# A change to a kernel

A Trainium2 kernel in raw Bass. Each change is traced through the code before it is run; then its result is given, and at the end why.

## The inputs

From the reference program:

~~~python
D_MODEL = 1024
BATCH = 1
SEQ = 512
DEPTH = 2
CHUNK = 64
Q_BLOCK = 128
NORM_EPS = 1e-6
ROPE_THETA = 500000.0
A_HEADS = 8
A_KV_HEADS = 2
A_HEAD_DIM = 64
IDX_HEADS = 4
IDX_DIM = 64
TOPK_MAX = 256
ROT_DIM = A_HEAD_DIM // 4
B_HEADS = 8
B_HEAD_DIM = 64
B_LEFT_CHUNKS = 8
B_MAX_REL = 128
C_HEADS = 4
C_HEAD_DIM = 128
C_CONV = 4
A_WIDTH = A_HEADS * A_HEAD_DIM
A_KV_WIDTH = A_KV_HEADS * A_HEAD_DIM
B_WIDTH = B_HEADS * B_HEAD_DIM
C_WIDTH = C_HEADS * C_HEAD_DIM
BRANCH_WIDTH = 512
N_BRANCH = 3
IN_SPLITS = (A_WIDTH, A_KV_WIDTH, A_KV_WIDTH, IDX_HEADS * IDX_DIM, IDX_DIM, IDX_HEADS, A_WIDTH,
             B_WIDTH, B_WIDTH, B_WIDTH, B_WIDTH,
             C_WIDTH, C_WIDTH, C_WIDTH, C_HEADS, C_HEADS, C_WIDTH, C_WIDTH,
             N_BRANCH * D_MODEL)
IN_WIDTH = sum(IN_SPLITS)
kernel_name = 'hybrid_dsa_chunkattn_mlstm_block'
_drawn_inputs = setup_inputs
def setup_inputs(seed: int = 0) -> dict:
    key = jax.random.key(seed)
    ks = jax.random.split(key, 13)
    f32 = jnp.float32
    x = jax.random.normal(ks[0], (BATCH, SEQ, D_MODEL), f32)
    norm_g = 1.0 + 0.01 * jax.random.normal(ks[1], (DEPTH, D_MODEL), f32)
    w_in = jax.random.normal(ks[2], (DEPTH, D_MODEL, IN_WIDTH), f32) * D_MODEL ** -0.5
    b_in = 0.01 * jax.random.normal(ks[3], (DEPTH, IN_WIDTH), f32)
    f_bias = jax.random.uniform(ks[4], (DEPTH, C_HEADS), f32, 3.0, 6.0)
    conv_w = jax.random.normal(ks[5], (DEPTH, C_CONV, 2 * C_WIDTH), f32) * C_CONV ** -0.5
    conv_b = 0.01 * jax.random.normal(ks[6], (DEPTH, 2 * C_WIDTH), f32)
    rel_bias = 0.1 * jax.random.normal(ks[7], (DEPTH, B_HEADS, 2 * B_MAX_REL + 1), f32)
    c_norm_w = 1.0 + 0.01 * jax.random.normal(ks[8], (DEPTH, C_WIDTH), f32)
    w_branch = jax.random.normal(ks[9], (DEPTH, N_BRANCH, BRANCH_WIDTH, D_MODEL), f32) * BRANCH_WIDTH ** -0.5
    w_out = jax.random.normal(ks[10], (DEPTH, D_MODEL, D_MODEL), f32) * D_MODEL ** -0.5
    final_g = 1.0 + 0.01 * jax.random.normal(ks[11], (D_MODEL,), f32)
    return {'x': x, 'norm_g': norm_g, 'w_in': w_in, 'b_in': b_in, 'f_bias': f_bias, 'conv_w': conv_w,
            'conv_b': conv_b, 'rel_bias': rel_bias, 'c_norm_w': c_norm_w, 'w_branch': w_branch,
            'w_out': w_out, 'final_g': final_g}
def setup_inputs(seed=0):
    import zlib
    import numpy as np
    out = dict(_drawn_inputs(seed))
    spreads = {}
    factors = {'norm_g': 4.762, 'conv_b': 8.0, 'rel_bias': 8.0, 'c_norm_w': 8.0, 'final_g': 5.656}
    for name, (base, spread) in spreads.items():
        noise = np.random.default_rng([zlib.crc32(name.encode()), seed]).standard_normal(out[name].shape)
        drawn = base * np.exp(spread * noise) if base else spread * noise
        out[name] = __import__('jax').numpy.asarray(drawn.astype(out[name].dtype))
    for name, factor in factors.items():
        out[name] = (out[name] * factor).astype(out[name].dtype)
    return out
~~~

## The kernel

This version passes the check below. Parts that the changes do not touch are left out, as marked.

~~~python
from contextlib import ExitStack
import concourse.bass as bass
from concourse import mybir
F32 = mybir.dt.float32
F32R = mybir.dt.float32r
BF16 = mybir.dt.bfloat16
ALU = mybir.AluOpType
ACT = mybir.ActivationFunctionType
P = 128
DEPTH, SEQ, D = 2, 512, 1024
NT = SEQ // P
DC = D // P
HEADS, HD = 8, 64
IDX_HEADS = 4
TOPK = 128
CH = 4
BR = 4
EPS = 1e-6
NEG = -1.0e30
INADMISSIBLE = -1.0e38
TAKEN = -3.0e38
U_IQ, U_IK, U_AK, U_AV, U_AQ = 0, 2, 3, 4, 5
U_BQ, U_BK, U_BV, U_CQ, U_CK, U_CV, U_AZ, U_BZ, U_CO, U_CZ = 9, 13, 17, 21, 25, 29, 33, 37, 41, 45
PROJ = 49
MIX = DC * 6
UNITS = PROJ + MIX + DC
LOADS = PROJ + MIX // 2 + DC
U_OUT = PROJ + MIX
PASSES = 3 * DC
XG_UNITS = 3
RAW_X = (4, 3)
FREE = 1
LATE = 7 * P
SPLIT = 5 * P
HALF = SEQ // 2
WHOLE = DC - 2
WARM = 13
SLOTS = 2
RAW = 4
PIECE = 2
ROW_I, ROW_IW, ROW_F = HD, HD + 4, 96
C_GATE = PROJ
C_NORM, C_CONVB, C_CONVW, C_CNORM, C_FBIAS, PCOLS = C_GATE + 24, C_GATE + 32, C_GATE + 40, C_GATE + 72, C_GATE + 76, C_GATE + 81
C_SWAP = C_FBIAS + 1
K_ID, K_CHUNK, K_CAUSAL, K_COS, K_SIN, KCOLS, K_SEL = 0, 128, 256, 384, 896, 1408, 1408
INDEX_AT = {U_AK + 7: 2, U_AK + 11: 3}
STACKS_A = {5: ("ak_hi",), 9: ("ak_lo", "aq_hi"), 10: ("aq_lo",)}
CUT = ("cut", None)
ROUNDS = {U_AK + n: 4 if n == 10 else 2 for n in range(4, 12)}
TWICE = (11, 13, 15, 17, 19, 21)
STACK_AT = {}
# ... lines 52 to 57 left out
CONV_AT = {u: c for c, u in enumerate((22, 23, 24, 26, 27, 28, 30, 31))}
ROWS_AT = {25: (1, 2), 29: (3, 4), 32: (5,)}
# ... lines 60 to 62 left out
    def push(n):
        seq.append(CUT)
        if n is not None:
            seq.append(("scores", n))
        flying.append(n)
        mlstm = any(m is not None and m >= 64 for m in flying[-4:])
        for back, kind in ((1, "exp"), (2, "turn_p"), (3, "values")) if mlstm else ((2, "exp"), (3, "turn_p"), (4, "values")):
            if len(flying) >= back and flying[-back] is not None:
                seq.append((kind, flying[-back]))
    def flush():
        for _ in range(3):
            push(None)
        flying.clear()
    def units(a, b):
        seq.extend(("unit", u) for u in range(a, b))
    def index(t):
        for h in range(IDX_HEADS):
            seq.extend((CUT, ("index", (t, h))))
    def topk(t, a=0, b=TOPK // 8):
        seq.append(("topk", (t, a, b)))
# ... lines 83 to 222 left out
SEQUENCES = [schedule(l) for l in range(DEPTH)]
SEQUENCE = SEQUENCES[-1]
def order(*kinds):
    steps = [s for s in SEQUENCE if s[0] in kinds]
    return {s: n for n, s in enumerate(steps)}, len(steps)
SCORE_USE, SCORE_USES = order("index", "scores")
SCORE_STEPS = sorted(SCORE_USE, key=SCORE_USE.get)
def by_mask(step):
    return step[0] == "scores" and step[1] < 64
def freed(l, use):
    own = [u for u in range(use % 2, SCORE_USES, 2) if not by_mask(SCORE_STEPS[u])]
    return l * len(own) + sum(u <= use for u in own)
SPARE_USE, SPARE_USES = order("turn_iw", "turn_v", "z_a", "z_b", "turn_c", "out_gate")
SPARE_USES += 2
ITEMS = 80
GROUPS = 24
ROPE, ROPES = order("rope")
STACK_HI, STACKS = order("iq_hi", "ik_hi", "ak_hi", "aq_hi", "bq_hi", "bk_hi")
STACK_LO, _ = order("iq_lo", "ik_lo", "ak_lo", "aq_lo", "bq_lo", "bk_lo")
DVE_STEPS = 250
def item(n):
    if n < 32:
        return "a", n % HEADS, n // HEADS
    if n < 64:
        return "b", (n - 32) // NT, n % NT
    return "c", (n - 64) // NT, n % NT
def group(n):
    return (n // 4, n % 4, 4) if n < 64 else (n // 2 - 16, n % 2, 2)
def evacs(l, n):
    return l * PROJ + n + 1
def slot_of(l, u):
    return (l * UNITS + u) % SLOTS
def raw_of(l, u):
    return (l * UNITS + u) % RAW
def build(nc, x_in, x_tok_in, w_full, w_mix, params_in, rel_in, gains_in, consts_in, out, x_kept):
    ctx = ExitStack()
    with ctx:
        cursor = [(nc.sbuf_base + 63) // 64 * 64]
        def at(name, shape, dt, offset):
            return nc.alloc_sbuf_tensor_at(name, shape, dt, offset=offset)
        def region(size):
            a = cursor[0]
            cursor[0] += (size + 31) // 32 * 32
            assert cursor[0] <= nc.sbuf_usable_end, cursor[0]
            return a
        def sb(name, shape, dt=F32):
            size = mybir.dt.size(dt)
            for s in shape[1:]:
                size *= s
            return at(name, shape, dt, region(size))
        ROW = SEQ * 4
        r0 = region(DC * ROW)
        xT = at("xT", [P, DC, SEQ], F32, r0)
# ... lines 276 to 320 left out
        MASK_AT = {1: 0, 2: 256, 3: 640}
# ... lines 322 to 325 left out
        SUM_AT = [0, 512, 896, 1152]
        TILE_AT = [0, 128, 384, 768]
        BLOCKS = [(TILE_AT[t] + s * P, SUM_AT[s] + (t - s) * P) for t in range(NT) for s in range(t + 1)]
# ... lines 329 to 332 left out
        ones = sb("ones", [P, SEQ])
# ... lines 334 to 336 left out
        par = sb("par", [P, PCOLS])
# ... lines 338 to 343 left out
        norm = sb("norm", [P, SEQ])
# ... lines 345 to 358 left out
        row_sum = sb("row_sum", [P, 8])
        row_inv = sb("row_inv", [P, 4])
        floor_t = sb("floor_t", [P, NT, CH])
        tok = sb("tok", [P, NT])
# ... lines 363 to 367 left out
        def psum(name):
            return ctx.enter_context(nc.psum_tensor(name, [P, SEQ], F32))
# ... lines 370 to 373 left out
        spare = psum("spare")
        def sem(name):
            return ctx.enter_context(nc.semaphore(name))
# ... lines 377 to 383 left out
        sq_ready, mean_ready, std_ready = sem("sq_ready"), sem("mean_ready"), sem("std_ready")
        hf_ready, h_hi_ready, h_even, h_odd = sem("hf_ready"), sem("h_hi_ready"), sem("h_even"), sem("h_odd")
        tok_ready, spread_ready = sem("tok_ready"), sem("spread_ready")
        spare_full, spare_free = sem("spare_full"), sem("spare_free")
# ... lines 388 to 411 left out
        h_full = [pad[:, 0, :], pad[:, 1, :], gated[:, :], z_tanh[:, :]]
# ... lines 413 to 415 left out
        def hold(eng, name):
            eng.sem_inc(held[name], 1)
        block = ctx.enter_context(nc.Block())
        @block.sync
        def _(sp):
            def load_x(c):
                sp.dma_start(xT[:, c:c + 2, :], x_in[c * P:(c + 2) * P, :].rearrange("(c p) n -> p c n", p=P)).then_inc(x_in_s[c // 2], 16)
            def load(l, u, b, source, nk):
                raw = raw_of(l, b)
                sp.wait_ge(split_full, l * UNITS + u + 1)
                sp.dma_start(w_raw[:, raw, 0:nk, :], source).then_inc(raw_full[raw], 16)
            def full(n):
                return w_full[bass.ds(n, 1), :, :].rearrange("a p (k c) -> (a p) k c", c=P)
            for l in range(DEPTH):
                def load_params():
                    sp.wait_ge(par_done, l * 3 + FREE)
                    sp.dma_start(par_next[:], params_in[bass.ds(l, 1), :, :].rearrange("a p c -> (a p) c")).then_inc(params_in_s, 16)
                def load_tokens(t):
                    sp.dma_start(stage[:, t, :], x_tok_in[t * P:(t + 1) * P, :]).then_inc(x_tok_s[t], 16)
# ... lines 435 to 454 left out
                for u in range(RAW if l == 0 else 0, PROJ):
                    load(l, u, u, full(l * LOADS + u), DC)
                    if u == RAW + 1 and l > 0:
                        sp.wait_ge(x_step, l * DC + DC)
                        sp.dma_start(x_kept, xT[:, :, :].rearrange("p c n -> p (c n)")).then_inc(x_kept_s, 16)
                    if u == U_CZ:
                        sp.wait_ge(score_full, l * SCORE_USES + SCORE_USE[("scores", 63)] + 1)
                        if l == 0:
                            sp.dma_start(xT[:, :, :], x_in.rearrange("(c p) n -> p c n", p=P)).then_inc(x_back_s, 16)
                        else:
                            sp.dma_start(xT[:, :, :].rearrange("p c n -> p (c n)"), x_kept).then_inc(x_back_s, 16)
                with sp.Fori(0, DC // 2) as i:
                    for b in range(12):
# ... lines 468 to 482 left out
        def _(pool):
            pool.sem_inc(split_full, RAW)
            pool.sem_inc(acc_full, SLOTS)
            pool.memset(ones[:], 1.0).then_inc(ones_ready, 1)
            pool.memset(decay_r[:].bitcast(F32), 0.0).then_inc(ones_ready, 1)
            for free in (*acc_free, spare_free, *score_free, *turn_free, out_free, mix_f, mix_ready, par_done):
                pool.sem_inc(free, FREE)
            def split(l, u, b, nk):
                slot, raw = slot_of(l, b), raw_of(l, b)
                pool.wait_ge(w_hi_done, l * UNITS + u + 1)
                for k in range(0, nk, PIECE):
                    part = slice(k, k + PIECE)
                    last = pool.tensor_tensor(w_lo[:, slot, part, :], w_raw[:, raw, part, :], w_hi[:, slot, part, :].bitcast(F32),
                                              ALU.subtract)
                last.then_inc(split_full, 1)
            for l in range(DEPTH):
# ... lines 499 to 501 left out
                for c in range(1, DC, 2):
# ... lines 503 to 506 left out
                    pool.wait_ge(h_hi_ready, l * DC + c + 1)
                    pool.tensor_tensor(h_lo[:, c, :], h_full[c % 4], h_hi[:, c, :].bitcast(F32), ALU.subtract).then_inc(h_odd, 1)
                with pool.Fori(0, (PROJ - done) // RAW) as i:
                    for b in range(done, RAW + done):
# ... lines 511 to 519 left out
        @block.tensor
        def _(pe):
            pe.wait_ge(ones_ready, 1)
            for _ in range(WARM):
                pe.matmul(spare[:, 0:P], ones[:, 0:P], ones[:, 0:P], start=True, stop=True)
            pe.wait_ge(ones_ready, 2)
            def product(l, u, b, more, hi, lo, nk, first=0, to=PASSES, per_chunk=None, last_chunk_late=False):
                slot, uses = slot_of(l, b), more + (l * UNITS + b) // SLOTS
                if first == 0:
                    pe.wait_ge(w_hi_done, l * UNITS + u + 1)
                    pe.wait_ge(acc_free[slot], uses + FREE)
                passes = [*range(3 * nk)]
                if last_chunk_late:
                    passes = [*range(2 * nk - 2), *range(2 * nk, 3 * nk - 1), 2 * nk - 2, 2 * nk - 1, 3 * nk - 1]
                for place in range(first, min(to, 3 * nk)):
                    i = passes[place]
                    if i == 2 * nk:
                        pe.wait_ge(split_full, l * UNITS + u + (RAW + 1))
                    k = i // 2 if i < 2 * nk else i - 2 * nk
                    if per_chunk and i < 2 * nk and i % 2 == 0:
                        per_chunk(k)
                    w, x = (w_lo, hi) if i >= 2 * nk else (w_hi, lo if i % 2 else hi)
                    last = pe.matmul(acc[slot][:, :], w[:, slot, k, :], x[:, k, :], start=(place == 0), stop=(place == 3 * nk - 1))
                if to == PASSES:
                    last.then_inc(acc_full, 1)
            def use_spare(l, step):
                pe.wait_ge(spare_free, l * SPARE_USES + SPARE_USE[step] + 2 + FREE)
            def norm_sum(n):
                if n == 0:
                    pe.sem_inc(spare_full, 1)
                    return
                pe.wait_ge(spare_free, n * SPARE_USES + FREE)
                pe.wait_ge(sq_ready, n)
                for t in range(NT):
                    last = pe.matmul(spare[:, t:t + 1], norm[:, t * P:(t + 1) * P], ones[:, 0:1], start=True, stop=True)
                last.then_inc(spare_full, 1)
            def norm_spread(n):
                pe.wait_ge(spread_ready, n + 1)
                pe.matmul(spare[:, :], ones[:, 0:P], turn[:, :], start=True, stop=True).then_inc(spare_full, 1)
            def half_product(half, c, first, to):
                u = DEPTH * UNITS - DC + c
                slot, cols = u % SLOTS, slice(half * HALF, (half + 1) * HALF)
                if first == 0:
                    pe.wait_ge(w_hi_done, u + 1)
                    pe.wait_ge(acc_free[slot], u // SLOTS + half + FREE)
                for i in range(first, to):
                    if i == 2 * DC:
                        pe.wait_ge(split_full, u + RAW + 1)
                    k = i // 2 if i < 2 * DC else i - 2 * DC
                    w, x = (w_lo, merged_hi) if i >= 2 * DC else (w_hi, merged_lo if i % 2 else merged_hi)
                    last = pe.matmul(acc[slot][:, cols], w[:, slot, k, :], x[:, k, cols], start=(i == 0), stop=(i == PASSES - 1))
                if to == PASSES:
                    last.then_inc(acc_full, 1)
            def half_sums(half):
                parts = [(spare, ps_o)[half][:, 0:1], (ps_o, spare)[half][:, 0:1]]
                pe.wait_ge(last_chain, 4 * half + 2)
                for p in range(2):
                    t = 2 * half + p
                    pe.matmul(parts[p], norm[:, t * P:(t + 1) * P], ones[:, 0:1], start=True, stop=False)
                pe.wait_ge(last_squares, half + 1)
                for p in range(2):
                    t = 2 * half + p
                    last = pe.matmul(parts[p], turn[:, t * P:(t + 1) * P], ones[:, 0:1], start=False, stop=True)
                last.then_inc(last_sums, 1)
            def half_turn(half, c):
                n = 2 * half + c
                pe.wait_ge(gain_ready, n + 1)
                pe.wait_ge(turned_free, n - 3)
                for t in (2 * half, 2 * half + 1):
                    last = pe.transpose((ps_s + ps_t)[n % 4][:, t * P:(t + 1) * P], x_gain[:, c, t * P:(t + 1) * P], ident)
                last.then_inc(turned_full, 1)
            def turn_x(c):
                pe.wait_ge(gain_ready, c + 1)
                if c >= 4:
                    pe.wait_ge(turned_free, c - 3)
                for t in range(NT):
                    last = pe.transpose((ps_s + ps_t)[c % 4][:, t * P:(t + 1) * P], x_gain[:, c, t * P:(t + 1) * P], ident)
                last.then_inc(turned_full, 1)
            def scores_bank(l, step):
                use = SCORE_USE[step]
                was, of = (use - 2, l) if use >= 2 else (use - 2 + SCORE_USES, l - 1)
                if of >= 0 and by_mask(SCORE_STEPS[was]):
                    pe.wait_ge(max_ready, of * 64 + SCORE_STEPS[was][1] + 1)
                elif of >= 0:
                    pe.wait_ge(score_free[use % 2], freed(of, was) + FREE)
                return ps_s[use % 2]
            for l in range(DEPTH):
                for kind, n in SEQUENCES[l]:
# ... lines 608 to 617 left out
                    elif kind == "turn_iw":
# ... lines 619 to 622 left out
                        for t in range(NT):
                            last = pe.transpose(spare[:, t * 2 * CH:(t + 1) * 2 * CH],
                                                i_iw_row[:, t * P:(t + 1) * P], ident[0:2 * CH, 0:2 * CH])
                        last.then_inc(spare_full, 1)
                    elif kind == "turn_v":
                        use_spare(l, step)
                        pe.wait_ge(evac, evacs(l, n))
                        for t in range(NT):
                            last = pe.transpose(spare[:, t * P:(t + 1) * P], pad[:, n % 2, t * P:(t + 1) * P], ident)
                        last.then_inc(spare_full, 1)
                    elif kind == "index":
                        t, h = n
# ... lines 635 to 640 left out
                    elif kind == "scores":
# ... lines 642 to 656 left out
                        else:
# ... lines 658 to 662 left out
                            pe.matmul(bank[:, t * P:w], sel_r[:, h * P:(h + 1) * P], decay_r[:, o + t * P:o + w], start=True, stop=False)
                            pe.matmul(bank[:, t * P:w], ident_b[:, :], causal_b[:, :], start=False, stop=True).then_inc(score_full, 1)
                            pe.wait_ge(turn_free[n % 2], l * (ITEMS // 2) + n // 2 + FREE)
                            pe.wait_ge(conv_done, l * 2 * CH + 2 * CH)
                            for s in range(t + 1):
# ... lines 668 to 670 left out
                    elif kind == "turn_p":
                        branch, h, t = item(n)
                        if branch != "c":
                            pe.wait_ge(turn_free[n % 2], l * (ITEMS // 2) + n // 2 + FREE)
                            pe.wait_ge(prob_ready, l * ITEMS + n + 1)
                            for s in range(t + 1):
                                last = pe.transpose(ps_t[n % 2][:, s * P:(s + 1) * P], prob[:, n % 3, s * P:(s + 1) * P], ident)
                            last.then_inc(turn_full, 1)
                    elif kind == "values":
                        branch, h, t = item(n)
                        pe.wait_ge(turn_free[n % 2], l * (ITEMS // 2) + n // 2 + 1 + FREE)
                        g, place, size = group(n)
                        if place == 0:
                            pe.wait_ge(out_free, l * GROUPS + g + FREE)
                        if branch != "c":
                            pe.wait_ge(spare_free, l * SPARE_USES + SPARE_USE[("turn_v", U_AV if branch == "a" else U_CQ - 1)] + 3 + FREE)
                            v, f = (av, h // BR * HD) if branch == "a" else (bv, h * HD)
                            for s in range(t + 1):
                                last = pe.matmul(ps_o[:, place * HD:(place + 1) * HD], prob_t[:, n % 2, s * P:(s + 1) * P],
                                                 v[:, s, f:f + HD], start=(s == 0), stop=(s == t))
                        else:
                            pe.wait_ge(spare_free, l * SPARE_USES + SPARE_USE[("turn_v", U_AZ - 1)] + 3 + FREE)
                            pe.wait_ge(ones_col, l + 1)
                            for s in range(t + 1):
# ... lines 695 to 702 left out
                    elif kind in ("z_a", "z_b"):
                        use_spare(l, step)
                        pe.wait_ge(out_free, l * GROUPS + (8 if kind == "z_a" else 16) + FREE)
                        for t in range(NT):
                            last = pe.transpose(spare[:, t * P:(t + 1) * P], att[kind[2]][:, t, n * P:(n + 1) * P], ident)
                        last.then_inc(spare_full, 1)
                    elif kind == "turn_c":
                        use_spare(l, step)
                        pe.wait_ge(floor_ready, l + 1)
                        hold(pe, "pe")
                        for t in range(NT):
                            pe.transpose(spare[:, t * CH:(t + 1) * CH], source[:, t * P:(t + 1) * P], ident[0:CH, 0:CH])
                            last = pe.transpose(spare[:, (NT + t) * CH:(NT + t + 1) * CH], run_max[:, t * P:(t + 1) * P],
                                                ident[0:CH, 0:CH])
                        last.then_inc(spare_full, 1)
                    elif kind == "out_gate":
                        use_spare(l, step)
                        pe.wait_ge(evac, evacs(l, U_CO + n))
                        for t in range(NT):
                            last = pe.transpose(spare[:, t * P:(t + 1) * P], (z_tanh, z)[n % 2][:, t * P:(t + 1) * P], ident)
                        last.then_inc(spare_full, 1)
                with pe.Fori(0, DC) as j:
                    for b in range(3):
# ... lines 726 to 729 left out
                product(l, U_OUT, U_OUT, 0, merged_hi, merged_lo, DC, per_chunk=
                        lambda k: pe.wait_ge(mix_ready, l * DC + (k + 1 + FREE)), last_chunk_late=True)
                product(l, U_OUT + 1, U_OUT + 1, 0, merged_hi, merged_lo, DC)
                for c in range(2, DC if l < DEPTH - 1 else WHOLE):
# ... lines 734 to 750 left out
        def _(act):
            def keep_turned(c):
                act.wait_ge(turned_full, c + 1)
                act.activation(turned[:, :, c * P:(c + 1) * P], (ps_s + ps_t)[c % 4][:, :].rearrange("p (t q) -> p t q", t=NT), ACT.Copy)\
                   .then_inc(turned_free, 1)
            def high_part(l, first, uses, b, nk=DC):
                raw, slot = raw_of(l, b), slot_of(l, b)
                act.wait_ge(raw_full[raw], (uses + ((l * UNITS + b) // RAW + 1)) * 16)
                act.wait_ge(acc_full, l * UNITS + first + (b + 1))
                act.activation(w_hi[:, slot, 0:nk, :], w_raw[:, raw, 0:nk, :], ACT.Copy).then_inc(w_hi_done, 1)
# ... lines 761 to 763 left out
            for c in range(DC):
                if c % 2 == 0:
                    act.wait_ge(x_in_s[c // 2], 16)
                act.activation(xg_hi[:, c, :], xT[:, c, :], ACT.Copy, scale=gains[:, c:c + 1]).then_inc(xg_hi_done, 1)
                if c % 2 and c < 4:
                    high_part(0, 0, 0, c // 2)
            for l in range(DEPTH):
# ... lines 771 to 776 left out
                def z_tile(zn, which):
                    return ((z_tanh[:, :], z[:, :]) if zn < 8 or zn % 2 == 0 else (prob[:, 0, :], prob[:, 1, :]))[which]
                def read_sums(n):
# ... lines 780 to 810 left out
                        return
                    if n == U_AK:
                        dst = ak[:, :]
                    elif U_AQ <= n < U_BQ:
                        dst, scale, bias = aq[:, n - U_AQ, :], HD ** -0.5, par_eighth[:, n:n + 1]
                    elif U_BQ <= n < U_BK:
                        dst, scale, bias = bq[:, n - U_BQ, :], HD ** -0.5, par_eighth[:, n:n + 1]
                    elif U_BK <= n < U_BV:
                        dst = bk[:, n - U_BK, :]
                    elif U_CQ <= n < U_CV:
                        dst = conv_x[n - U_CQ]
                    else:
                        dst = pad[:, n % 2, :]
                        if n == U_AV:
                            act.wait_ge(h_even, (l + 1) * (DC // 2))
                            act.wait_ge(h_odd, (l + 1) * (DC // 2))
                        elif n >= U_BV + 2:
                            was = n - 2 if n < U_CQ or n >= U_CV + 2 else n - 2 - (U_CV - U_CQ)
                            act.wait_ge(spare_full, l * SPARE_USES + SPARE_USE[("turn_v", was)] + 3)
                    act.activation(dst, src, ACT.Identity, bias=bias, scale=scale).then_inc(evac, 1)
                    act.wait_ge(evac, evacs(l, n))
                    act.sem_inc(free, 1)
                for kind, n in SEQUENCES[l]:
                    step = (kind, n)
                    if kind == "unit":
                        read_sums(n)
                        high_part(l, 0, 0, n + 2)
                    elif kind == "read":
                        read_sums(n)
                    elif kind == "high":
                        high_part(l, 0, 0, n)
                    elif kind == "norm_sum":
                        act.wait_ge(mean_ready, l + 1)
                        act.activation(tok[:, :], tok[:, :], ACT.Sqrt).then_inc(std_ready, 1)
                        act.wait_ge(params_in_s, l * 16 + 16)
                        act.activation(par[:, :], par_next[:, :], ACT.Copy).then_inc(par_done, 1)
                        act.activation(par_half[:, :], par_next[:, :], ACT.Copy, scale=0.5).then_inc(par_done, 1)
                        act.activation(par_eighth[:, :], par_next[:, :], ACT.Copy, scale=HD ** -0.5).then_inc(par_done, 1)
                        act.wait_ge(par_done, l * 3 + 3 + FREE)
                    elif kind == "squares":
                        for t in range(2):
                            act.wait_ge(x_tok_s[t], 16)
                            if t:
                                act.wait_ge(sums_ready, 1)
                            act.activation(prob[:, 0:2, :].rearrange("p a n -> p (a n)"), stage[:, t, :], ACT.Square,
                                           accum_out=row_sum[:, t:t + 1]).then_inc(sums_ready, 1)
                    elif kind == "fixed":
                        act.wait_ge(consts_in_s[0], 16)
                        act.wait_ge(consts_in_s[1], 16)
                        act.activation(ident_b[:, :], ident, ACT.Copy).then_inc(const_ready, 1)
                        act.activation(causal_b[:, :], consts[:, K_CAUSAL:K_CAUSAL + P], ACT.Copy).then_inc(const_ready, 1)
                        act.wait_ge(consts_in_s[3], 16)
                        act.activation(sel_r[:, :], sel_f[:, :], ACT.Copy).then_inc(const_ready, 1)
                    elif kind == "h":
                        act.wait_ge(hf_ready, l * DC + n + 1)
                        act.activation(h_hi[:, n, :], h_full[n % 4], ACT.Copy).then_inc(h_hi_ready, 1)
                    elif kind == "turn_v":
                        act.wait_ge(spare_full, l * SPARE_USES + SPARE_USE[step] + 3)
                        if n == U_AV:
                            dst = av[:, :, :]
                        else:
                            dst = bv[:, :, (n - U_BV) * P:(n - U_BV + 1) * P] if n < U_CQ else cv[:, :, n - U_CV, 0:P]
                        act.activation(dst, spare[:, :].rearrange("p (t c) -> p t c", t=NT), ACT.Copy).then_inc(spare_free, 1)
                    elif kind == "iq_hi":
                        if n == 0:
                            if l > 0:
                                act.wait_ge(x_kept_s, 16 * l)
# ... lines 878 to 914 left out
                    elif kind == "conv" and n[1] == 3:
# ... lines 916 to 919 left out
                        act.activation(conv_acc[c][:, :], conv_x[c], ACT.Identity, bias=par[:, C_CONVB + c:C_CONVB + c + 1],
                                       scale=par[:, C_CONVW + 24 + c:C_CONVW + 24 + c + 1]).then_inc(conv_tap, 1)
                    elif kind == "conv_gate":
                        act.wait_ge(conv_sum, l * 8 + n + 1)
# ... lines 924 to 938 left out
                    elif kind == "exp":
                        branch, h, t = item(n)
                        if branch != "c":
                            act.wait_ge(max_ready, l * 64 + n + 1)
                            act.activation(prob[:, n % 3, 0:(t + 1) * P], prob[:, n % 3, 0:(t + 1) * P], ACT.Exp,
                                           bias=neg_max[:, n % 4:n % 4 + 1], scale=-1.0,
                                           accum_out=row_sum[:, n % 8:n % 8 + 1]).then_inc(prob_ready, 1)
                        else:
                            use = SCORE_USE[("scores", n)]
# ... lines 948 to 950 left out
                            else:
                                act.wait_ge(turn_free[(n - 3) % 2], l * (ITEMS // 2) + (n - 3) // 2 + 1 + FREE)
                            if n == 64:
                                act.wait_ge(spare_free, l * SPARE_USES + SPARE_USE[("turn_c", 0)] + 3 + FREE)
                            for s in range(t + 1):
                                last = act.activation(prob[:, n % 3, s * P:(s + 1) * P], ps_s[use % 2][:, s * P:(s + 1) * P],
# ... lines 957 to 974 left out
                    elif kind == "log":
                        act.wait_ge(log_ready, l * 2 + 1)
                        act.activation(log1p, log1p, ACT.Ln, bias=ones[0:CH, 0:1]).then_inc(log_ready, 1)
                    elif kind == "row_parts":
                        act.wait_ge(rows_ready, l + 1)
# ... lines 980 to 983 left out
                    elif kind == "deviation":
                        act.wait_ge(var_ready, l + 1)
                        act.activation(dev[:, :, :], dev[:, :, :], ACT.Sqrt).then_inc(dev_ready, 1)
                act.wait_ge(y_ready, l * 12 + 12)
                with act.Fori(0, DC // 2) as i:
                    for j in range(2):
                        for b in range(3):
                            act.wait_ge(acc_full, l * UNITS + i * 12 + (PROJ + 6 * j + b + SLOTS + 1))
                            if b == 0:
                                act.wait_ge(mix_f, l * DC + i * 2 + (j + FREE))
                            act.activation(prob[:, b, :], acc[slot_of(l, PROJ + b)][:, :], ACT.Tanh,
                                           bias=par_half[:, bass.ds(i * 2 + (C_GATE + DC * b + j), 1)], scale=0.5).then_inc(gate_ready, 1)
# ... lines 996 to 999 left out
                        high_part(l, i * 12, i * 3, PROJ + 6 * j + 6)
                        act.wait_ge(mix_f, l * DC + i * 2 + (j + 1 + FREE))
                        act.activation(merged_hi[:, bass.ds(i * 2 + j, 1), :], gated[:, :].rearrange("p (a n) -> p a n", a=1), ACT.Copy,
                                       scale=0.5).then_inc(mix_hi, 1)
# ... lines 1004 to 1022 left out
            def half_gain(half, c):
                cols = slice(half * HALF, (half + 1) * HALF)
                act.wait_ge(x_step, DEPTH * DC + 2 * half + c + 1)
                act.activation(x_gain[:, c, cols], xT[:, c, cols], ACT.Copy, scale=gains[:, DEPTH * DC + c:DEPTH * DC + c + 1])\
                   .then_inc(gain_ready, 1)
            def keep_half(half, c):
                n, tiles = 2 * half + c, slice(2 * half, 2 * half + 2)
                act.wait_ge(turned_full, n + 1)
                act.activation(turned[:, tiles, c * P:(c + 1) * P],
                               (ps_s + ps_t)[n % 4][:, half * HALF:(half + 1) * HALF].rearrange("p (t q) -> p t q", t=2), ACT.Copy)\
                   .then_inc(turned_free, 1)
            for half in range(2):
# ... lines 1035 to 1043 left out
                act.wait_ge(last_mean, half + 1)
                act.activation(tok[:, 2 * half:2 * half + 2], tok[:, 2 * half:2 * half + 2], ACT.Sqrt).then_inc(last_std, 1)
                act.wait_ge(last_tok, half + 1)
                n = 2 * half + WHOLE + 1
                act.wait_ge(turned_full, n + 1)
                for t in (2 * half, 2 * half + 1):
                    last = act.activation(turned[:, t, D - P:D], (ps_s + ps_t)[n % 4][:, t * P:(t + 1) * P], ACT.Copy, scale=tok[:, t:t + 1])
                    if t == NT - 1:
                        last = act.activation(turned[:, t, SPLIT:LATE], turned[:, t, SPLIT:LATE], ACT.Copy, scale=tok[:, t:t + 1])
                    last.then_inc(post_x[1], 1)
        @block.vector
        def _(dve):
            count = [0]
            def link(ins):
                count[0] += 1
                ins.then_inc(chain, 1)
                dve.wait_ge(chain, base[0] + count[0])
            base = [0]
            dve.wait_ge(ones_ready, 2)
            dve.wait_ge(consts_in_s[2], 16)
            for c in range(DC):
                if c % 2 == 0:
                    dve.wait_ge(x_in_s[c // 2], 16)
                dve.wait_ge(xg_hi_done, c + 1)
                dve.scalar_tensor_tensor(xg_lo[:, c, :], xT[:, c, :], gains[:, c:c + 1], xg_hi[:, c, :].bitcast(F32),
                                         ALU.mult, ALU.subtract).then_inc(xg_ready, 1)
            dve.sem_inc(x_step, DC)
            PRE = 0
            def norm_mean(n):
                if n == 0:
                    for t in (2, 3):
                        dve.wait_ge(x_tok_s[t], 16)
                        if t == 3:
                            dve.wait_ge(sums_done, 1)
                        dve.tensor_tensor_reduce(out=score[:, :, :].rearrange("p a n -> p (a n)"), in0=stage[:, t, :], in1=stage[:, t, :], scale=1.0, scalar=0.0,
                                                 op0=ALU.mult, op1=ALU.add, accum_out=row_sum[:, t:t + 1]).then_inc(sums_done, 1)
                    dve.wait_ge(sums_done, 2)
                    dve.wait_ge(sums_ready, 2)
                    dve.wait_ge(consts_in_s[0], 16)
                else:
                    dve.wait_ge(spare_full, n * SPARE_USES + 1)
                dve.tensor_scalar(tok[:, :], spare[:, 0:NT] if n else row_sum[:, 0:NT], 1.0 / D, EPS, ALU.mult, ALU.add)\
                   .then_inc(mean_ready, 1)
            def norm_factor(n):
                dve.wait_ge(std_ready, n + 1)
                dve.reciprocal(tok[:, :], tok[:, :]).then_inc(tok_ready, 1)
                dve.wait_ge(tok_ready, n + 1)
            def norms(n):
                norm_mean(n)
                norm_factor(n)
                dve.tensor_tensor(turn[:, :].rearrange("p (t q) -> p t q", t=NT), ident.unsqueeze(1).broadcast_to([P, NT, P]),
                                  tok[:, :].unsqueeze(2).broadcast_to([P, NT, P]), ALU.mult).then_inc(spread_ready, 1)
                dve.sem_inc(spare_free, 1)
                dve.wait_ge(spare_full, n * SPARE_USES + 2)
            for l in range(DEPTH):
                base[0] = l * DVE_STEPS
                count[0] = 0
                def h_lo_part(c):
                    dve.wait_ge(h_hi_ready, l * DC + c + 1)
                    dve.tensor_tensor(h_lo[:, c, :], h_full[c % 4], h_hi[:, c, :].bitcast(F32), ALU.subtract).then_inc(h_even, 1)
                if l > 0:
                    dve.wait_ge(xg_hi_done, l * DC + DC)
                    dve.scalar_tensor_tensor(xg_lo[:, DC - 1, :], xT[:, DC - 1, :], gains[:, bass.ds(l * DC + (DC - 1), 1)],
                                             xg_hi[:, DC - 1, :].bitcast(F32), ALU.mult, ALU.subtract).then_inc(xg_ready, 1)
                for kind, n in SEQUENCES[l]:
                    step = (kind, n)
                    if kind == "norm_sum":
                        norms(l)
                        dve.wait_ge(par_done, l * 3 + 1 + FREE)
                    elif kind == "h":
                        if n >= 4:
                            dve.wait_ge((h_even, h_odd)[n % 2], l * (DC // 2) + n // 2 - 1)
                        dve.scalar_tensor_tensor(h_full[n % 4], xT[:, n, :], par[:, C_NORM + n:C_NORM + n + 1], spare[:, :],
                                                 ALU.mult, ALU.mult).then_inc(hf_ready, 1)
                        if n % 2:
                            h_lo_part(n - 1)
                        if n == DC - 1 and l == 0:
                            dve.wait_ge(h_odd, DC // 2 - 1)
                            dve.wait_ge(h_hi_ready, DC)
                            dve.tensor_tensor(h_lo[:, n, :], h_full[n % 4], h_hi[:, n, :].bitcast(F32), ALU.subtract).then_inc(h_odd, 1)
                    elif kind == "turn_iw":
                        dve.wait_ge(spare_full, l * SPARE_USES + SPARE_USE[step] + 3)
                        link(dve.tensor_scalar(iw[:, :, :], spare[:, 0:NT * 2 * CH].rearrange("p (t h) -> p t h", t=NT)[:, :, CH:2 * CH],
                                               HD ** -0.5 * IDX_HEADS ** -0.5, None, ALU.mult))
                        dve.sem_inc(spare_free, 1)
                    elif kind == "scale":
                        for n in range(RAW_X[l]):
                            dve.wait_ge(evac, evacs(l, n))
                            t = iq[:, n, :] if n < U_IK else ik[:, :] if n == U_IK else ak[:, :]
                            link(dve.tensor_tensor(t, t, spare[:, :], ALU.mult))
                        dve.wait_ge(hf_ready, l * DC + DC)
                        dve.sem_inc(spare_free, 1)
                        link(dve.tensor_scalar(i_iw_row[:, :], ik[ROW_I:ROW_I + 2 * CH, :], par[ROW_I:ROW_I + 2 * CH, U_IK:U_IK + 1],
                                               None, ALU.add))
                        link(dve.tensor_scalar(f_row[:, :], ik[ROW_F:ROW_F + CH, :], par[ROW_F:ROW_F + CH, U_IK:U_IK + 1],
                                               par[ROW_F:ROW_F + CH, C_FBIAS:C_FBIAS + 1], ALU.add, ALU.add))
                        dve.sem_inc(small_ready, 1)
                    elif kind == "rope":
                        dve.wait_ge(evac, evacs(l, n))
                        t = (iq[:, n, :] if n < U_IK else ik[:, :] if n == U_IK else ak[:, :] if n == U_AK else aq[:, n - U_AQ, :])
                        if n == 0:
                            dve.wait_ge(consts_in_s[1], 16)
                        swap = [i + 8 if i < 8 else i - 8 if i < 16 else i for i in range(32)]
                        link(dve.stream_shuffle(turn[:, :], t, swap))
                        if n < RAW_X[l]:
                            link(dve.scalar_tensor_tensor(ps_o[:, :], turn[:, :], par[:, C_SWAP + n:C_SWAP + n + 1], sin, ALU.add, ALU.mult))
                            link(dve.scalar_tensor_tensor(t, t, par[:, n:n + 1], cos, ALU.add, ALU.mult))
                        else:
                            link(dve.tensor_tensor(ps_o[:, :], turn[:, :], sin, ALU.mult))
                            link(dve.tensor_tensor(t, t, cos, ALU.mult))
                        dve.tensor_tensor(t, t, ps_o[:, :], ALU.add).then_inc(roped, 1)
                        dve.wait_ge(roped, l * ROPES + ROPE[step] + 1)
                    elif kind == "index":
                        t, h = n
                        use = SCORE_USE[step]
                        w = (t + 1) * P
                        dve.wait_ge(score_free[use % 2], freed(l, use) + FREE)
                        dst = score[:, t % 2, 0:w]
                        if h == 0:
                            dve.tensor_scalar(dst, ps_t[h % 2][:, 0:w], iw[:, t, h:h + 1], None, ALU.mult).then_inc(score_part, 1)
                        else:
                            dve.scalar_tensor_tensor(dst, ps_t[h % 2][:, 0:w], iw[:, t, h:h + 1], dst, ALU.mult, ALU.add)\
                               .then_inc(score_part, 1)
# ... lines 1167 to 1226 left out
                    elif kind == "conv_gate":
                        dve.wait_ge(conv_tanh, l * 8 + n + 1)
                        dve.scalar_tensor_tensor(conv_x[n], z_tanh[:, :], 1.0, conv_acc[n][:, :], ALU.add, ALU.mult).then_inc(conv_done, 1)
                        dve.wait_ge(conv_done, l * 8 + n + 1)
                    elif kind == "scores":
# ... lines 1232 to 1287 left out
                    elif kind in ("z_a", "z_b"):
                        zn = "ab".index(kind[2]) * BR + n
                        dve.wait_ge(z_ready, l * 12 + zn + 1)
                        link(dve.scalar_tensor_tensor(z[:, :], z_tanh[:, :], 1.0, z[:, :], ALU.add, ALU.mult))
                        dve.wait_ge(spare_full, l * SPARE_USES + SPARE_USE[step] + 3)
                        dve.scalar_tensor_tensor(gated[:, :], z[:, :], 0.5, spare[:, :], ALU.mult, ALU.mult).then_inc(gated_ready, 1)
                        dve.wait_ge(gated_ready, l * 12 + zn + 1)
                        dve.sem_inc(spare_free, 1)
# ... lines 1296 to 1318 left out
                    elif kind == "turn_c":
                        dve.wait_ge(spare_full, l * SPARE_USES + SPARE_USE[step] + 3)
                        link(dve.tensor_copy(source_t[:, :, :], spare[:, 0:NT * CH].rearrange("p (t h) -> p t h", t=NT)))
                        link(dve.tensor_copy(floor_t[:, :, :], spare[:, NT * CH:2 * NT * CH].rearrange("p (t h) -> p t h", t=NT)))
# ... lines 1323 to 1329 left out
                    elif kind == "out_gate":
                        dve.wait_ge(spare_full, l * SPARE_USES + SPARE_USE[step] + 3)
                        y = att["c"][:, :, n * P:(n + 1) * P]
                        dve.scalar_tensor_tensor(y, spare[:, :].rearrange("p (t q) -> p t q", t=NT), 1.0, y, ALU.add, ALU.mult)\
# ... lines 1334 to 1339 left out
                    elif kind == "deviation":
                        dve.tensor_scalar(dev[:, :, :], moments[:, :, :, 1], 4.0 * EPS, None, ALU.add).then_inc(var_ready, 1)
                        dve.wait_ge(dev_ready, l + 1)
                        link(dve.reciprocal(dev[:, :, :], dev[:, :, :]))
# ... lines 1344 to 1350 left out
                with dve.Fori(0, DC) as j:
                    for b in range(3):
                        dve.wait_ge(acc_full, l * UNITS + j * 6 + (PROJ + 3 + b + SLOTS + 1))
                        dve.wait_ge(gate_ready, l * 24 + j * 3 + (b + 1))
                        if b == 0:
                            dve.wait_ge(mix_ready, l * DC + j + FREE)
                        dve.scalar_tensor_tensor((gated, z, z)[b][:, :], prob[:, b, :], 1.0, acc[slot_of(l, PROJ + 3 + b)][:, :], ALU.add, ALU.mult)\
                           .then_inc(chain_mix, 1)
                        dve.wait_ge(chain_mix, l * (4 * DC) + j * 4 + ((1, 2, 4)[b]))
                        dve.sem_inc(acc_free[slot_of(l, PROJ + 3 + b)], 1)
                        if b == 1:
                            dve.tensor_tensor(gated[:, :], gated[:, :], z[:, :], ALU.add).then_inc(chain_mix, 1)
                            dve.wait_ge(chain_mix, l * (4 * DC) + j * 4 + 3)
                    dve.tensor_tensor(gated[:, :], gated[:, :], z[:, :], ALU.add).then_inc(mix_f, 1)
                    dve.wait_ge(mix_hi, l * DC + j + 1)
                    dve.scalar_tensor_tensor(merged_lo[:, bass.ds(j, 1), :], gated[:, :].rearrange("p (a n) -> p a n", a=1), 0.5,
                                             merged_hi[:, bass.ds(j, 1), :].bitcast(F32), ALU.mult, ALU.subtract).then_inc(mix_ready, 1)
                dve.memset(norm[:, :], 0.0).then_inc(chain_out, 1)
                dve.wait_ge(chain_out, l * (2 * DC + 1) + 1)
                hold(dve, "dve")
                dve.wait_ge(x_back_s, 16 * (l + 1))
                def x_update(c, chunk, b):
                    slot = slot_of(l, U_OUT + b)
                    xc, part = xT[:, chunk, :], "p (a n) -> p a n"
                    dve.wait_ge(acc_full, l * UNITS + c + (U_OUT + SLOTS + 1))
                    dve.tensor_tensor(xc, xc, acc[slot][:, :].rearrange(part, a=1), ALU.add).then_inc(x_step, 1)
                    dve.wait_ge(x_step, l * DC + c + (DC + 1))
                    dve.sem_inc(acc_free[slot], 1)
                    dve.tensor_tensor(turn[:, :].rearrange(part, a=1), xc, xc, ALU.mult).then_inc(chain_out, 1)
                    dve.wait_ge(chain_out, l * (2 * DC + 1) + c * 2 + 2)
                    dve.tensor_tensor(norm[:, :], norm[:, :], turn[:, :], ALU.add).then_inc(chain_out, 1)
                    dve.wait_ge(chain_out, l * (2 * DC + 1) + c * 2 + 3)
                def xg_low(c, chunk, gain):
                    dve.wait_ge(xg_hi_done, l * DC + c + (DC + 1))
                    dve.scalar_tensor_tensor(xg_lo[:, chunk, :], xT[:, chunk, :], gain, xg_hi[:, chunk, :].bitcast(F32),
                                             ALU.mult, ALU.subtract).then_inc(xg_ready, 1)
# ... lines 1387 to 1392 left out
            def half_update(half, c):
                n, cols = 2 * half + c, slice(half * HALF, (half + 1) * HALF)
                x, u = xT[:, c, cols], DEPTH * UNITS - DC + c
                dve.wait_ge(acc_full, DEPTH * UNITS - DC + n + SLOTS + 1)
                dve.tensor_tensor(x, x, acc[u % SLOTS][:, cols], ALU.add).then_inc(x_step, 1)
                dve.wait_ge(x_step, DEPTH * DC + n + 1)
                dve.sem_inc(acc_free[u % SLOTS], 1)
# ... lines 1400 to 1407 left out
            def half_factor(half):
                both = tok[:, 2 * half:2 * half + 2]
                dve.wait_ge(last_sums, half + 1)
                for p in range(2):
                    last = dve.tensor_scalar(tok[:, 2 * half + p:2 * half + p + 1], (spare, ps_o)[(half + p) % 2][:, 0:1], 1.0 / D, EPS,
                                             ALU.mult, ALU.add)
                last.then_inc(last_mean, 1)
                dve.wait_ge(last_std, half + 1)
                dve.reciprocal(both, both).then_inc(last_tok, 1)
                dve.wait_ge(last_tok, half + 1)
# ... lines 1418 to 1425 left out
def kernel(**inputs):
# ... lines 1427 to 1433 left out
    def cols(start):
        return np.arange(start, start + P)
# ... lines 1436 to 1446 left out
    def take(m, c):
        padded = np.concatenate([m, np.zeros(m.shape[:-1] + (1,), f32)], axis=-1)
        return padded[..., c]
    def unit(m, c):
        t = take(m, c)
        return t.reshape(DEPTH, -1, P, P).transpose(0, 2, 1, 3).reshape(DEPTH, P, -1)
# ... lines 1453 to 1456 left out
    def chunks(m):
        return m.reshape(DEPTH, -1, P).transpose(0, 2, 1)
# ... lines 1459 to 1489 left out
    args = [nc.dram_tensor(k, v.shape, mybir.dt.from_np(v.dtype), kind="ExternalInput").ap() for k, v in arrays.items()]
    out = nc.dram_tensor("out", (SEQ, D), F32, kind="ExternalOutput").ap()
    x_kept = nc.dram_tensor("x_kept", (P, DC * SEQ), F32, kind="Internal").ap()
# ... lines 1493 to 1496 left out
~~~

## The check

Each version is built for the chip and then run in the instruction-level simulator with its race detector on. The run must end, and the outputs must be finite and agree with the reference within bounds. A version can fail by a data race, a semaphore race, a deadlock, NaN or inf, wrong values, a read of memory that it has not written, or a refusal by the build. The simulator fills memory that was never written with NaN and refuses most reads of bytes that still belong to an earlier tile.

## Change 1, to the kernel above

~~~diff
--- before.py
+++ after.py
@@ -550,10 +550,11 @@
                     return
                 pe.wait_ge(spare_free, n * SPARE_USES + FREE)
                 pe.wait_ge(sq_ready, n)
-                for t in range(NT):
-                    last = pe.matmul(spare[:, t:t + 1], norm[:, t * P:(t + 1) * P], ones[:, 0:1], start=True, stop=True)
-                last.then_inc(spare_full, 1)
+                pe.matmul(spare[:, :], ones[:, 0:P], norm[:, :], start=True, stop=True).then_inc(spare_full, 1)
             def norm_spread(n):
+                if n > 0:
+                    pe.sem_inc(spare_full, 1)
+                    return
                 pe.wait_ge(spread_ready, n + 1)
                 pe.matmul(spare[:, :], ones[:, 0:P], turn[:, :], start=True, stop=True).then_inc(spare_full, 1)
             def half_product(half, c, first, to):
@@ -841,7 +842,8 @@
                         high_part(l, 0, 0, n)
                     elif kind == "norm_sum":
                         act.wait_ge(mean_ready, l + 1)
-                        act.activation(tok[:, :], tok[:, :], ACT.Sqrt).then_inc(std_ready, 1)
+                        mean = tok if l == 0 else norm
+                        act.activation(mean[:, :], mean[:, :], ACT.Sqrt).then_inc(std_ready, 1)
                         act.wait_ge(params_in_s, l * 16 + 16)
                         act.activation(par[:, :], par_next[:, :], ACT.Copy).then_inc(par_done, 1)
                         act.activation(par_half[:, :], par_next[:, :], ACT.Copy, scale=0.5).then_inc(par_done, 1)
@@ -1080,15 +1082,21 @@
                     dve.wait_ge(sums_done, 2)
                     dve.wait_ge(sums_ready, 2)
                     dve.wait_ge(consts_in_s[0], 16)
-                else:
-                    dve.wait_ge(spare_full, n * SPARE_USES + 1)
-                dve.tensor_scalar(tok[:, :], spare[:, 0:NT] if n else row_sum[:, 0:NT], 1.0 / D, EPS, ALU.mult, ALU.add)\
-                   .then_inc(mean_ready, 1)
+                dve.tensor_scalar(tok[:, :], row_sum[:, 0:NT], 1.0 / D, EPS, ALU.mult, ALU.add).then_inc(mean_ready, 1)
             def norm_factor(n):
                 dve.wait_ge(std_ready, n + 1)
                 dve.reciprocal(tok[:, :], tok[:, :]).then_inc(tok_ready, 1)
                 dve.wait_ge(tok_ready, n + 1)
             def norms(n):
+                if n > 0:
+                    dve.wait_ge(spare_full, n * SPARE_USES + 1)
+                    dve.tensor_scalar(norm[:, :], spare[:, :], 1.0 / D, EPS, ALU.mult, ALU.add).then_inc(mean_ready, 1)
+                    dve.sem_inc(spare_free, 1)
+                    dve.wait_ge(std_ready, n + 1)
+                    dve.reciprocal(norm[:, :], norm[:, :]).then_inc(tok_ready, 1)
+                    dve.wait_ge(tok_ready, n + 1)
+                    dve.wait_ge(spare_full, n * SPARE_USES + 2)
+                    return
                 norm_mean(n)
                 norm_factor(n)
                 dve.tensor_tensor(turn[:, :].rearrange("p (t q) -> p t q", t=NT), ident.unsqueeze(1).broadcast_to([P, NT, P]),
@@ -1113,7 +1121,7 @@
                     elif kind == "h":
                         if n >= 4:
                             dve.wait_ge((h_even, h_odd)[n % 2], l * (DC // 2) + n // 2 - 1)
-                        dve.scalar_tensor_tensor(h_full[n % 4], xT[:, n, :], par[:, C_NORM + n:C_NORM + n + 1], spare[:, :],
+                        dve.scalar_tensor_tensor(h_full[n % 4], xT[:, n, :], par[:, C_NORM + n:C_NORM + n + 1], (spare, norm)[l][:, :],
                                                  ALU.mult, ALU.mult).then_inc(hf_ready, 1)
                         if n % 2:
                             h_lo_part(n - 1)
@@ -1130,7 +1138,7 @@
                         for n in range(RAW_X[l]):
                             dve.wait_ge(evac, evacs(l, n))
                             t = iq[:, n, :] if n < U_IK else ik[:, :] if n == U_IK else ak[:, :]
-                            link(dve.tensor_tensor(t, t, spare[:, :], ALU.mult))
+                            link(dve.tensor_tensor(t, t, (spare, norm)[l][:, :], ALU.mult))
                         dve.wait_ge(hf_ready, l * DC + DC)
                         dve.sem_inc(spare_free, 1)
                         link(dve.tensor_scalar(i_iw_row[:, :], ik[ROW_I:ROW_I + 2 * CH, :], par[ROW_I:ROW_I + 2 * CH, U_IK:U_IK + 1],
~~~

### Trace

1. The diff, hunk by hunk.
- Hunk 1 (PE `norm_sum`, n > 0): four one-column matmuls become one matmul `spare[:, :] = ones[:, 0:P].T @ norm[:, :]`, with one increment of `spare_full`. `norm_spread` for n > 0 becomes a bare `pe.sem_inc(spare_full, 1)`; its `spread_ready` wait and its matmul go.
- Hunk 2 (ACT `norm_sum`): Sqrt runs in place on `tok` for l = 0 and on `norm` [128, 512] for l = 1; `std_ready` as before.
- Hunk 3 (DVE): `norm_mean` keeps only the n = 0 form. `norms(n > 0)` writes `norm` from `spare`, increments `mean_ready`, `spare_free` and `tok_ready`, waits on `std_ready`, `tok_ready` and `spare_full`. It no longer writes `turn` or increments `spread_ready`.
- Hunk 4 (DVE `h`): the second tensor input is `norm` for l = 1, `spare` for l = 0.
- Hunk 5 (DVE `scale`): the same choice.

2. Values. In layer 0 `x_update` adds `turn = xc * xc` into `norm` after `dve.memset(norm[:, :], 0.0)`, so `norm[p, tok]` is the sum of squares over the 8 chunks for feature row p. The new matmul gives out[m, tok] = sum over p of `norm[p, tok]`, for all 128 rows m. Then `1.0 / D`, `EPS`, Sqrt and reciprocal give the factor per token on every partition. The old spread, `ones.T @ (ident * tok)`, gave the same layout. The arithmetic agrees.

3. Legality. The output is 512 fp32 columns, one bank, the same shape as the spread matmul, with `start=True, stop=True`. `tensor_scalar(norm, spare)` has one PSUM input. In `h`, `xT[:, n, :]`, `par[:, ...]` and `norm[:, :]` all start at partition 0; so do `t` and `norm` in `scale`. No tensor is added, so no space changes.

4. The counts. Write S for `SPARE_USES`, and FREE = 1. Layer 0: `spare_full` gains 1 from `norm_sum(0)`, 1 from the spread, S − 2 from the ordered steps, total S. `spare_free` starts at 1 and gains 1 in `norms`, 1 in `scale`, S − 2 from the steps, total S + 1. Layer 1: PE waits `spare_free >= S + 1` and `sq_ready >= 1`, then the matmul adds 1 and `norm_spread(1)` adds 1. DVE adds 1 in `norms(1)` and 1 in `scale`. Each layer still contributes S to both, so later thresholds such as `l * SPARE_USES + SPARE_USE[step] + 3` are reachable. `spread_ready` loses its second increment and its second wait together. `mean_ready`, `std_ready`, `tok_ready` each still reach 2. No wait starves.

5. Which increment meets `dve.wait_ge(spare_full, n * SPARE_USES + 1)` at n = 1? Before `norm_sum(1)` the value is exactly S: PE's wait `spare_free >= S + 1` needs every layer-0 reader of `spare` to have freed it, and each reader waited on its `spare_full` increment. Two increments of 1 follow:
- A: `pe.matmul(spare[:, :], ones[:, 0:P], norm[:, :], ...).then_inc(spare_full, 1)`, which fires when the matmul completes.
- B: `pe.sem_inc(spare_full, 1)` in `norm_spread(1)`.
The Trainium skill, "PSUM — Partial Sum Buffer", states that a sequencer instruction waits only for earlier instructions to be dispatched, not completed, so an increment issued there can fire while a matmul is in flight. B is such an increment.

6. What held the second increment back before the change? The line `pe.wait_ge(spread_ready, 2)`. DVE raised `spread_ready` only after waiting `spare_full >= S + 1`, the mean, the Sqrt and the reciprocal. The second increment was therefore after A and after DVE's wait. The new `if n > 0:` returns before that line, so this chain is gone. In the printed code B carries no wait of its own.

7. Can another PE wait between A and B restore the order? The calls of `norm_sum` and `norm_spread` (lines 608 to 617) and `schedule` are left out. From the printed lines, DVE in `norms(1)` sits at `spare_full >= S + 1`, then at `spare_full >= S + 2`, before any `h` or `scale` step of layer 1. So a PE wait between A and B cannot depend on DVE work after `norms(1)`; inside `norms(1)` DVE raises only `mean_ready`, `spare_free` and `tok_ready`, and no printed PE line outside `use_spare`, `norm_sum` and `values` waits on those. The waits that `product` makes itself (`w_hi_done`, `acc_free`, `split_full`), its `per_chunk` hook apart, concern weights and the `acc` slots. For slot reuse, a unit issued after A and freed by ACT would imply A complete, since matmuls finish in program order, but no printed line shows such a wait ahead of B.

8. Following it through. With B first, `spare_full` goes S to S + 1 while the matmul is still writing. DVE's wait passes and `dve.tensor_scalar(norm[:, :], spare[:, :], ...)` reads the bank PE is writing and writes `norm`, which that matmul reads as its moving operand. With A first, the wait passes correctly. The wait at S + 1 can be met by either increment, and this lies ahead of the read in DVE's stream; the unordered accesses to `spare` and `norm` follow from it.

9. The layer-0 stub `pe.sem_inc(spare_full, 1)` in `norm_sum(0)` differs: it precedes `pe.wait_ge(spread_ready, 1)` and the spread matmul in program order, and DVE at n = 0 waits only for the value 2, which needs both increments. At n = 1 the final wait for S + 2 likewise needs both, but it comes after the read it would have to guard.

10. The early `dve.sem_inc(spare_free, 1)` follows the `tensor_scalar` without a wait, so it can fire before `spare` is read. The next `use_spare` needs `S + 0 + 2 + 1 = S + 3`; the early increment gives S + 2, and the third comes from `scale`, after DVE has waited `std_ready >= 2`, which follows `mean_ready >= 2` and hence the read. That closes it.

11. The chain on `norm` after the read: `mean_ready >= 2` orders ACT's Sqrt, `std_ready >= 2` orders the reciprocal, `tok_ready >= 2` orders the `h` and `scale` reads. The end-of-layer `memset(norm)` follows `dve.wait_ge(hf_ready, l * DC + DC)` and the `link` waits in `scale`. Whether `norm` is used as scratch between `norms(1)` and `scale` lies in lines left out. `tok` at layer 1 is no longer written by the norm steps, and its printed later uses start with the writes in `half_factor`.

12. Weighing. Values, legality and totals hold. The fault is at the start of layer 1: `spare_full >= S + 1` has two possible satisfiers, the matmul's completion and an unordered sequencer increment. The data race on `spare` and `norm` is its consequence and comes after the wait. An unseen PE wait between the two increments could order them, but none is printed. The forecast is a failure by a semaphore race, with a data race on `spare` as the second likeliest report.

Verdict before the run: it fails with a semaphore race (chance of passing: 20 in 100).

### Result

The version failed with a semaphore race.

~~~text
SemaphoreRace: DVE (I-11307) waits for semaphore $133 spare_full >= 26, which can be met by PE (I-4208) (incremented it to 26) and also by PE (I-4225) (incremented it to 27): on hardware the wait may pass after either.
~~~

## Trying a fix

Steps 5 and 6 found it. With `SPARE_USES` = 25, DVE I-11307 is the wait for 26 in `norms(1)`; PE I-4208 raises `spare_full` to 26 (increment A), I-4225 to 27 (increment B). B must follow DVE's wait, which `mean_ready` >= 2 proves.

~~~diff
--- before.py
+++ after.py
@@ -554,4 +554,5 @@
             def norm_spread(n):
                 if n > 0:
+                    pe.wait_ge(mean_ready, n + 1)
                     pe.sem_inc(spare_full, 1)
                     return
~~~

DVE raises `mean_ready` to 2 only when the `tensor_scalar` behind its wait completes, so B is ordered after that wait. The removed `spread_ready` wait sat here and came later in the chain, so no new cycle appears, and all counts stay. The remaining risk is a use of `norm` as scratch in left-out lines before `scale`, or a left-out reader of the values no longer written. A pass is likely. Chance of passing: 85 in 100.

The patched version passed the check.

The pass confirms that B, placed behind `pe.wait_ge(mean_ready, n + 1)`, can no longer meet DVE's wait; the patched version was not run on a chip. The statement above that B must follow DVE's wait was too strict: B would be safe as well if it were ordered only after increment A, the one that the wait counts. The patch cures the fault and keeps the whole change. It gives up PE running past the stub before DVE's `tensor_scalar` completes; the kernel before the change waited there for `spread_ready`, which DVE raises later in its chain. The run shows no fault from `norm` as scratch, which the forecast left open.

## Why change 1 failed

The rule comes from the Trainium skill, "PSUM — Partial Sum Buffer": a sequencer instruction waits only for earlier instructions to be dispatched, so its increment may land before a matmul's completion increment. Before the change `pe.wait_ge(spread_ready, n + 1)` kept the second increment behind DVE's wait. On a chip (not run), an early increment could let DVE read `spare` and overwrite `norm` while the matmul is in flight; the same page calls such a bank overlap a collision with wrong data.

The trace in hindsight. Steps 5 and 6 hold and decided the case. Step 7 rested on left-out lines (the calls of `norm_sum` and `norm_spread`, `schedule`); the message settles that no PE wait there ordered the increments. The race on `spare` and `norm` in step 8 was a consequence, and the patch removes it too. The early `dve.sem_inc(spare_free, 1)` of step 10 stays in the patched version, which passed. Step 11's doubt about `norm` as scratch rested on left-out lines; the patched version shows no such fault in the simulator.

To carry over. When a matmul with `.then_inc` is replaced by a bare `sem_inc` to keep a count, list the waits that went with it and check, for each threshold on that semaphore that does not count the bare increment, that this increment is ordered after the wait or after the increments that the wait counts. Either order is enough.
